# A change to a kernel

A Trainium2 kernel in raw Bass for eight cores. Each change is traced through the code before it is run; then its result is given, and at the end why.

## The inputs

From the reference program:

~~~python
D_MODEL = 1024
BATCH = 1
SEQ = 512
DEPTH = 1
SSD_EXPAND = 2
SSD_D_INNER = SSD_EXPAND * D_MODEL
SSD_HEAD_DIM = 64
SSD_HEADS = SSD_D_INNER // SSD_HEAD_DIM
SSD_GROUPS = 4
SSD_HEADS_PER_GROUP = SSD_HEADS // SSD_GROUPS
SSD_STATE = 128
SSD_CONV = 4
SSD_CHUNK = 128
SSD_BC = SSD_GROUPS * SSD_STATE
SSD_XBC = SSD_D_INNER + 2 * SSD_BC
SSD_IN = SSD_D_INNER + SSD_XBC + SSD_HEADS
SGU_WIDTH = D_MODEL
SGU_GROUPS = 8
SGU_GROUP_DIM = SGU_WIDTH // SGU_GROUPS
SGU_CHUNK = 128
SGU_IN = 2 * SGU_WIDTH
N_BRANCH = 2
GATE_IN = N_BRANCH * D_MODEL
IN_COLS = SSD_IN + SGU_IN + GATE_IN
MIX_WIDTH = SSD_D_INNER + SGU_WIDTH
D_FF = 2816
FFN_CONV = 3
NORM_EPS = 1e-6
LN_EPS = 1e-5
kernel_name = "hybrid_ssd_sgu_convffn_block"
~~~

The reference program's inputs, by name, type and shape, before any split over the cores:

~~~text
x: float32 [1, 512, 1024]
norm1_w: float32 [1, 1024]
w_in: float32 [1, 1024, 9248]
b_gate: float32 [1, 2048]
conv_a_w: float32 [1, 4, 3072]
conv_a_b: float32 [1, 3072]
dt_bias: float32 [1, 32]
a_log: float32 [1, 32]
d_skip: float32 [1, 32]
ssd_norm_w: float32 [1, 2048]
uv_b: float32 [1, 2048]
v_ln_w: float32 [1, 1024]
v_ln_b: float32 [1, 1024]
w_spatial: float32 [1, 8, 128, 128]
b_spatial: float32 [1, 8, 128]
w_branch: float32 [1, 3072, 1024]
w_out: float32 [1, 1024, 1024]
norm2_w: float32 [1, 1024]
w_up: float32 [1, 1024, 5632]
conv_f_w: float32 [1, 3, 5632]
conv_f_b: float32 [1, 5632]
w_down: float32 [1, 2816, 1024]
final_norm_w: float32 [1024]
~~~

## The kernel

This version passes the check below. Parts that the changes do not touch are left out, as marked.

~~~python
from contextlib import ExitStack
import numpy as np
import concourse.bass as bass
from concourse import mybir
F32 = mybir.dt.float32
F32R = mybir.dt.float32r
ALU = mybir.AluOpType
ACT = mybir.ActivationFunctionType
CORES = 8
P = 128
W = 512
D = 1024
S = 512
NT = S // P
KD = D // P
DI = 2048
NH, HD, NG = 32, 64, 4
# ... lines 18 to 20 left out
KF = FF // P
# ... lines 22 to 24 left out
ROWS = OWN + HALO
WIN = S - ROWS
CW = ROWS + 4
# ... lines 28 to 31 left out
BLOCK4 = 4 * ROWS
NORM_EPS, LN_EPS = 1e-6, 1e-5
Z0, X0, B0, C0, DT0 = 0, DI, 2 * DI, 2 * DI + 512, 2 * DI + 1024
# ... lines 35 to 38 left out
C_CFB = C_CFW + 132
C_UB = C_CFB + 44
C_GA, C_GB, C_SKIP = C_UB + 8, C_UB + 16, C_UB + 24
# ... lines 42 to 50 stand in the diff
ORDER += [f"down{FG - 2}", f"down{FG - 1}"]
U = {name: n for n, name in enumerate(ORDER)}
NU = len(ORDER)
SPLIT = ["B0", "B1"] + [f"X{j}{half}" for j in range(NG) for half in range(2)] + ["V00", "V01", "V10", "V11"]
WARM_UP = 9
FIRST, SECOND = slice(0, 2 * W), slice(2 * W, 4 * W)
QUARTERS = [slice(i * W, (i + 1) * W) for i in range(4)]
# ... lines 58 to 70 stand in the diff
        self.eng, self.sem, self.k = eng, sem, 0
    def mark(self, ins):
# ... lines 73 to 79 left out
def build_program(nc):
# ... lines 81 to 94 left out
    with ExitStack() as ctx:
        def sb(name, shape, dt=F32):
            return ctx.enter_context(nc.sbuf_tensor(name, shape, dt))
        def sem(name):
            return ctx.enter_context(nc.semaphore(name))
# ... lines 100 to 106 left out
        ident = sb("ident", [P, P])
        upto = sb("upto", [P, P])
        after = sb("after", [P, P])
# ... lines 110 to 127 left out
        xs = sb("xs", [P, 4, S])
        xw = sb("xw", [P, PT, W])
        bc = sb("bc", [P, PT, NG, ROWS])
        seg = sb("seg", [P, NH * ROWS])
# ... lines 132 to 138 left out
        ys = sb("ys", [P, 3, 4, ROWS])
# ... lines 140 to 142 left out
        ut = sb("ut", [P, KD, ROWS])
        ga = sb("ga", [P, KD, ROWS])
        gb = sb("gb", [P, KD, ROWS])
        pacc = sb("pacc", [P, KD, ROWS])
# ... lines 147 to 164 left out
        mt, ht, n2, xt, sqh, ul, qu = (eight(late_part(KD * ROWS)) for _ in range(7))
        row_diag = late_part(ROWS)[0:ROWS, :]
        y_diag = late_part(ROWS)[0:ROWS, :]
# ... lines 168 to 182 left out
        rows_of = lambda k: nwin[:, k, CW - ROWS:CW]
# ... lines 184 to 187 left out
        narrow = ctx.enter_context(nc.psum_tensor("narrow", [P, 2, W], F32))
        aux = ctx.enter_context(nc.psum_tensor("aux", [P, 2, W], F32))
        ssq_bank = narrow[:, 0, 0:2 * NT + 2].rearrange("p (t i) -> p t i", i=2)
        rb_bank = narrow[:, 1, :]
        bank = lambda job: aux[:, J[job] % 2, :]
        bank4 = lambda job: four(bank(job)[:, 0:BLOCK4])
        nbank = lambda g: narrow[:, NARROW.index(g) % 2, :]
        nbank4 = lambda g: four(nbank(g)[:, 0:BLOCK4])
# ... lines 196 to 199 left out
        quarters_used, units_done = sem("quarters_used"), sem("units_done")
        wide_free = [sem(f"wide_free{i}") for i in range(4)]
        narrow_free = [sem(f"narrow_free{i}") for i in range(2)]
        aux_ready = sem("aux_ready")
# ... lines 204 to 216 left out
        scaled, first_tap, conv_ready, silu_ready = (sem("scaled"), sem("first_tap"), sem("conv_ready"),
                                                     sem("silu_ready"))
        skip_ready = sem("skip_ready")
        cwin_ready, m_ready = sem("cwin_ready"), sem("m_ready")
# ... lines 221 to 227 stand in the diff
        down_done, down_moved = sem("down_done"), sem("down_moved")
        out_sq, out_sum, weighted, stored = sem("out_sq"), sem("out_sum"), sem("weighted"), sem("stored")
        final = [sem(f"final{c}") for c in range(2)]
        dve_steps, pool_steps = sem("dve_steps"), sem("pool_steps")
        def wait_loaded(eng, u, kk=0):
            if u < 2:
                eng.wait_ge(quarter_in[4 * u + kk], 16)
            else:
                eng.wait_ge(loaded[u % LOADS], 16 * (u // LOADS + (1 if u % LOADS > 1 else 0)))
# ... lines 237 to 242 left out
        def wait_bank(eng, job):
            eng.wait_ge(aux_ready, J[job] + 1)
        def wait_end(eng, group):
            eng.wait_ge(units_done, ENDS[group] + 1)
        free_bank = lambda job: aux_free[J[job] % 2]
        free_narrow = lambda g: narrow_free[NARROW.index(g) % 2]
        def wait_freed(eng, job):
            eng.wait_ge(free_bank(job), J[job] // 2 + 1)
        def wait_taken(eng, group):
            eng.wait_ge(free_narrow(group), NARROW.index(group) // 2 + 1)
# ... lines 253 to 257 left out
        def _(sp_eng):
            sp_eng.dma_start(par[:, :], chan).then_inc(par_in, 16)
            for u in range(NU):
# ... lines 261 to 267 left out
                elif u >= HALVED:
                    sp_eng.dma_start(loaded_unit(u)[:, FIRST], units[u, :, FIRST]).then_inc(half_in[u - HALVED], 16)
                    sp_eng.dma_start(loaded_unit(u)[:, SECOND], units[u, :, SECOND]).then_inc(loaded[u % LOADS], 16)
                else:
                    sp_eng.dma_start(loaded_unit(u), units[u]).then_inc(loaded[u % LOADS], 16)
                if u == 0:
                    sp_eng.dma_start(wdt, w_dt).then_inc(wdt_in, 16)
                if u == 1:
                    sp_eng.dma_start(valid[:, :], valid_in).then_inc(small_in, 16)
                    sp_eng.dma_start(flat(heads), heads_in.rearrange("a n -> (a n)")
# ... lines 278 to 284 stand in the diff
                    sp_eng.dma_start(sp2.rearrange("p g t -> p (g t)"), sp_in[1, 0:64]).then_inc(late_in, 16)
                    sp_eng.dma_start(bsp.rearrange("p g t -> p (g t)"),
                                     sb_in.partition_broadcast(P)).then_inc(late_in, 16)
                if u == U["V11"] + LOADS:
                    sp_eng.dma_start(xt.rearrange("p g t -> p (g t)"), x_win).then_inc(xt_in, 16)
                if u == U["pb00"] + LOADS:
                    wait_bank(sp_eng, f"off{NG - 1}")
# ... lines 292 to 347 left out
        def _(act):
            A = nc.scalar.activation
            GELU = ACT.Gelu_apprx_tanh
            nxt = [0]
            def hi_to(last):
                while nxt[0] < min(last, 4 * len(SPLIT)):
                    q = nxt[0]
                    u, kk = U[SPLIT[q // 4]], q % 4
                    if q >= HIGHS:
                        wait_quarter_used(act, q - HIGHS)
                    wait_loaded(act, u, kk)
                    A(high(q), loaded_unit(u)[:, QUARTERS[kk]], ACT.Copy).then_inc(hi_ready, 1)
                    nxt[0] += 1
            col = lambda c: par[:, c:c + 1]
            def first_taps(n, tile):
                if n >= 2:
                    wait_bank(act, f"xt{n - 2}{PT}")
                    act.wait_ge(skip_ready, n - 1)
                elif n == 1:
                    wait_bank(act, f"cb{PT}")
                for f in range(4):
# ... lines 369 to 376 stand in the diff
            A(warm[:, :], minus_half[:, 0:1], ACT.Copy)
            hi_to(1)
            act.wait_ge(par_in, 16)
            for k in range(KD):
                act.wait_ge(x_in[k], 16)
                A(th(k, 0, S), xk(k), ACT.Copy, scale=col(C_N1 + k)).then_inc(t1_hi, 1)
                hi_to(min(k + 2, 6))
                if 0 < k <= POOL_SQUARES:
                    A(sq(k - 1), xk(k - 1), ACT.Square).then_inc(squares, 1)
# ... lines 386 to 393 left out
            def z_rows(j):
                wait_end(act, f"z{j}")
                if j >= 2:
                    act.wait_ge(ys_ready, j - 1)
                    act.wait_ge(y_sq, j - 1)
                A(zs[:, j % 2, :, :], nbank4(f"z{j}"), ACT.Silu).then_inc(free_narrow(f"z{j}"), 1)
            def per_channel(name, c, dst, bias, function):
                g = f"{name}{c}"
                wait_end(act, g)
                for f in range(4):
# ... lines 404 to 438 stand in the diff
                    act.wait_ge(ys_ready, 1)
                elif j > 1:
                    act.wait_ge(sq_added, j - 1)
                A(decay[:, :, :], bank4(f"e{j}"), ACT.Exp).then_inc(free_bank(f"e{j}"), 1)
            def square_y(j):
                act.wait_ge(gated, j + 1)
                A((decay if j else sqacc)[:, :, :], zs[:, j % 2, :, :], ACT.Square).then_inc(y_sq, 1)
# ... lines 446 to 451 stand in the diff
                    per_channel("gb", 0, gb, C_GB, ACT.Sigmoid)
                    per_channel("gb", 1, gb, C_GB, ACT.Sigmoid)
# ... lines 454 to 469 stand in the diff
                cut = slice(c * W, (c + 1) * W)
                act.wait_ge(units_done, U[f"V{c}1"] + 1)
                if c == 0:
                    act.wait_ge(m_ready, NG)
                A(vb[:, cut], wide[64:P, 2 * c + 1, :], ACT.Copy).then_inc(vb_low, 1)
                for i, v in enumerate((va, vb)):
                    act.wait_ge(v_sum, 2 * c + i + 1)
                    A(v[:, cut], v[:, cut], GELU).then_inc(wide_free[2 * c + i], 1)
# ... lines 478 to 485 stand in the diff
            square_h(0)
            square_h(1)
            wait_bank(act, "hrow")
            A(row_scale, bank("hrow")[:, 0:ROWS], ACT.Copy).then_inc(rows_ready, 1)
            for i in range(FG):
                act.wait_ge(f_conv, i + 1)
                A(cv[:, i % 2, 0:2, :], cv[:, i % 2, 0:2, :], ACT.Silu).then_inc(f_silu, 1)
            for c in range(2):
                act.wait_ge(down_done, c + 1)
                A(down_low[:, c * W:(c + 1) * W], wide[OWN:2 * OWN, c, :], ACT.Copy).then_inc(down_moved, 1)
# ... lines 496 to 504 left out
        def _(dve):
# ... lines 506 to 508 left out
            def lo_to(last):
                while nxt[0] < min(last, 4 * len(SPLIT)):
                    q = nxt[0]
                    u, part = U[SPLIT[q // 4]], QUARTERS[q % 4]
                    dve.wait_ge(hi_ready, q + 1)
                    V.tensor_tensor(low_unit(u)[:, part], loaded_unit(u)[:, part], high(q).bitcast(F32),
                                    ALU.subtract).then_inc(lo_ready, 1)
                    nxt[0] += 1
# ... lines 517 to 549 left out
            for k in range(KD):
                V.scalar_tensor_tensor(nwin[:, k, :], xk(k)[:, S - CW:S], col(C_N1 + k), rb[:, S - CW:S], ALU.mult,
                                       ALU.mult).then_inc(rows_normed, 1)
            lo_to(11)
            def norm_rows(n, u):
# ... lines 555 to 563 stand in the diff
                                dve.wait_ge(first_tap, 4 * n + f + 1)
                            else:
                                st.wait(last[f])
                            ins = V.scalar_tensor_tensor(xs[:, f, back:S], wide[:, f, 0:S - back],
                                                         col(C_CAW + 24 * (3 - back) + tile + f), xs[:, f, back:S],
                                                         ALU.mult, ALU.add)
                            if back < 3:
                                last[f] = st.mark(ins)
                            else:
                                ins.then_inc(conv_ready, 1)
# ... lines 574 to 582 left out
            for i in range(1, 4):
                ins = V.tensor_tensor(dpre, parts[:, :, i, :], dpre, ALU.add)
                if i < 3:
                    st.link(ins)
                else:
# ... lines 588 to 594 stand in the diff
            def c_tap(tap):
                for f in range(4):
# ... lines 597 to 600 left out
                    else:
                        st.wait(last[f])
# ... lines 603 to 605 left out
                    else:
                        ins.then_inc(free_narrow("C"), 1)
            c_tap(3)
            c_tap(2)
            dve.wait_ge(dt_exp, 1)
# ... lines 611 to 616 stand in the diff
            st.link(V.tensor_tensor(adt[:, :, :], adt[:, :, :], dex, ALU.mult))
            lo_to(14)
            dve.wait_ge(dt_ln, 1)
            st.link(V.tensor_tensor(dln, dln, adt[:, :, :], ALU.subtract))
            st.link(V.scalar_tensor_tensor(dt[:, :, :], dpre, 0.0, dln, ALU.max, ALU.add))
            st.link(V.tensor_tensor(dt[:, :, :], dt[:, :, :],
                                    valid[:, 0:NT].unsqueeze(2).to_broadcast([P, NT, NH]), ALU.mult))
# ... lines 624 to 636 stand in the diff
                dve.wait_ge(silu_ready, 4 * j + 8)
                if j:
                    dve.wait_ge(ys_ready, j)
                V.tensor_tensor(skipped[:, :, :], xs[:, :, WIN:S], cols(C_SKIP + 4 * j), ALU.mult).then_inc(skip_ready, 1)
            def turned_x(j, t):
                wait_bank(dve, f"xt{j}{t}")
                if t == 0 and j:
                    wait_bank(dve, f"off{j - 1}")
                if t == PT and j:
                    wait_bank(dve, f"yd{j - 1}")
                if t == 0 and j == 0:
                    dve.wait_ge(wgt_ready, 1)
                w = (wgt[:, t, j * HG:(j + 1) * HG] if t < PT else dt[:, PT, j * HG:(j + 1) * HG])
                V.tensor_tensor(by_head(xw[:, t, :] if t < PT else xwin[:, :]), by_head(bank(f"xt{j}{t}")),
                                per_head(w, P), ALU.mult).then_inc(free_bank(f"xt{j}{t}"), 1)
            def scan(j):
# ... lines 653 to 657 left out
                V.tensor_tensor(decay[:, :, :], bank4(f"off{j}"), decay[:, :, :],
                                ALU.mult).then_inc(free_bank(f"off{j}"), 1)
                st.wait(k1)
                wait_freed(dve, f"off{j}")
                V.tensor_tensor(tmp[:, :, :], tmp[:, :, :], decay[:, :, :], ALU.add).then_inc(free_bank(f"yd{j}"), 1)
                wait_freed(dve, f"yd{j}")
                wait_taken(dve, f"z{j}")
# ... lines 665 to 671 stand in the diff
                dve.wait_ge(y_sq, j + 1)
                if j > 1:
# ... lines 674 to 705 stand in the diff
                if c == 0:
                    dve.wait_ge(m_ready, NG)
                    dve.wait_ge(bias_in_place, 16)
                V.scalar_tensor_tensor(va[:, cut], wide[:, 2 * c, :], rst[:, PT:PT + 1], v_bias[:, cut], ALU.mult,
                                       ALU.add).then_inc(v_sum, 1)
                dve.wait_ge(vb_low, c + 1)
                st.link(V.tensor_tensor(vb[:, cut], wide[0:64, 2 * c + 1, :], vb[:, cut], ALU.add))
                V.scalar_tensor_tensor(vb[:, cut], vb[:, cut], rst[0:64, NT:NT + 1], v_bias[0:64, cut], ALU.mult,
                                       ALU.add).then_inc(v_sum, 1)
            two_tiles = ((va, P), (vb, 64))
            def v_stats(c):
                for i, (v, n) in enumerate(two_tiles):
# ... lines 718 to 731 stand in the diff
            st.wait(v_stats(1))
            for i, (v, n) in enumerate(two_tiles):
# ... lines 734 to 747 stand in the diff
                st.link(V.tensor_tensor(half(qu, c), half(qu, c), half(bsp, c), ALU.add))
                k = st.mark(V.tensor_tensor(half(qu, c), half(qu, c), half(ut, c), ALU.mult))
            st.wait(k)
            def gated_mix(c):
                wait_bank(dve, f"mix{c}")
# ... lines 753 to 782 stand in the diff
                wait_end(dve, f"wo{c}")
                V.tensor_tensor(half(ht, c), nbank4(f"wo{c}"), half(xt, c), ALU.add).then_inc(h_done, 1)
                dve.wait_ge(h_done, c + 1)
                V.tensor_tensor(half(n2, c), half(ht, c), cols(C_N2 + 4 * c), ALU.mult).then_inc(free_narrow(f"wo{c}"), 1)
            wait_bank(dve, "hsq")
            V.tensor_scalar(msy[0:ROWS, 3:4], bank("hsq")[0:ROWS, 0:1], 1.0 / D, NORM_EPS, ALU.mult,
                            ALU.add).then_inc(free_bank("hsq"), 1)
            dve.wait_ge(rst_ready, 4)
            st.link(V.tensor_tensor(rsy[0:ROWS, 5:6], rsy[0:ROWS, 3:4], valid[0:ROWS, NT:NT + 1], ALU.mult))
            V.tensor_scalar(row_diag, ident[0:ROWS, 0:ROWS], rsy[0:ROWS, 5:6], None, ALU.mult).then_inc(r2_ready, 1)
            dve.wait_ge(rows_ready, 1)
            def conv_up(i):
# ... lines 795 to 797 left out
                per_channel = lambda c: (par[:, c:c + 2 * KF].rearrange("p (a k) -> p a k", a=2)[:, :, 2 * i:2 * i + 2]
                                         .unsqueeze(3).to_broadcast([P, 2, 2, OWN]))
                wait_end(dve, f"up{i}")
                rows = scaled_rows[:, i % 2, :, :]
# ... lines 802 to 835 left out
        def _(pe):
            MM = nc.tensor.matmul
            turn = nc.tensor.transpose
            n_job = [0]
            def job(name):
                n = n_job[0]
                assert JOBS[n] == name, (JOBS[n], name)
                if n >= 2:
                    pe.wait_ge(aux_free[n % 2], n // 2)
# ... lines 845 to 853 stand in the diff
                    if group == 0:
                        pe.wait_ge(t1_lo, k + 1)
                    for f in range(4):
                        if half == 0 and kk == 0 and group:
# ... lines 858 to 860 left out
                        first, last = half == 0 and kk == 0, half == 1 and kk == 3
# ... lines 862 to 864 left out
                    if kk == 3:
                        ins.then_inc(units_done, 1)
                    else:
                        ins.then_inc(quarters_used, 1)
                    between(kk)
            def open_narrow(name):
# ... lines 871 to 895 stand in the diff
            b_dt = job("dt")
            def beside_b(half):
                def between(kk):
                    k = 4 * half + kk
                    if kk == 3:
                        pe.wait_ge(wdt_ready, 1)
                        for i in range(4):
                            ins = MM(b_dt[32 * i:32 * i + 32, :], wdt[:, 4 * half + i, :], xk(4 * half + i), start=half == 0,
                                     stop=half == 1)
                        if half:
                            ins.then_inc(aux_ready, 1)
                    if k == 5:
                        pe.wait_ge(dve_steps, KD - 1)
                        for t in range(NT + 1):
                            at_t = t * P if t < NT else VB
                            ins = MM(ssq_bank[:, t, :], sq(0)[:, at_t:at_t + P], ones[:, 0:2], start=True, stop=True)
                        ins.then_inc(ssq_ready, 1)
                    if k == 6:
                        pe.wait_ge(diag_ready, NT)
                        MM(rb_bank, ones[:, :], diag[:, :], start=True, stop=True).then_inc(rb_ready, 1)
# ... lines 916 to 927 left out
            ins.then_inc(aux_ready, 1)
            def b_rows(t):
                if t == 0:
                    pe.wait_ge(silu_ready, 4)
                    pe.wait_ge(cwin_ready, 1)
                b = job(f"cb{t}")
                for g in range(NG):
# ... lines 935 to 942 stand in the diff
                cut = b[:, t * NH:(t + 1) * NH]
                ins = MM(cut, after[:, :], adt[:, t, :], start=True, stop=t == PT - 1)
                for t2 in range(t + 1, PT):
                    ins = MM(cut, ones[:, :], adt[:, t2, :], start=False, stop=t2 == PT - 1)
            ins.then_inc(aux_ready, 1)
            def segments(c):
                b = job(f"seg{c}")
                pe.wait_ge(vseg_ready, c + 1)
                MM(b[:, 0:BLOCK4], after[:, :], vseg(c).rearrange("p a r -> p (a r)"), start=True,
                   stop=True).then_inc(aux_ready, 1)
            def decay_rows(j):
                b = job(f"e{j}")
                for h in range(HG):
                    t, f = h % 2, h // 2
                    n = j * HG + h
# ... lines 958 to 972 stand in the diff
                if j == 0:
# ... lines 974 to 980 left out
                ins.then_inc(aux_ready, 1)
                b = job(f"yd{j}")
                wait_freed(pe, f"xt{j}{PT}")
                pe.wait_ge(m_ready, j + 1)
                for h in range(HG):
                    i, f = h % 2, h // 2
# ... lines 987 to 1031 stand in the diff
                        pe.wait_ge(both_ready, 2)
                    wl = low_unit(u)[:, QUARTERS[kk]]
                    opens, closes = half == 0 and kk == 0, half == 1 and kk == 3
                    MM(first, th(k, VA, VA + P), high(q), start=opens, stop=False)
# ... lines 1036 to 1040 left out
                    if opens:
                        ins = MM(second[0:64, :], th(k, VB, VA), wl, start=False, stop=False)
                    if kk == 3:
                        ins.then_inc(units_done, 1)
# ... lines 1045 to 1066 stand in the diff
                for i, (v, s) in enumerate(((va, sp), (vb, sp2))):
                    for g in range(4):
                        for t in range(2):
                            at_d = (4 * c + g) * P + t * 64
# ... lines 1071 to 1079 stand in the diff
                    ins = MM(b[0:ROWS, 0:2], src[:, k, :], ones[:, 0:2], start=k == 0, stop=k == n - 1)
                ins.then_inc(aux_ready, 1)
            def row(name, src):
                b = job(name)
# ... lines 1084 to 1096 stand in the diff
                pe.wait_ge(m_done, q + 1)
                for c in range(2):
                    window(f"wo{c}", U[f"wo{c}{q}"], q == 0, q == 1, lambda kk: mt[:, 4 * q + kk, :])
# ... lines 1100 to 1110 left out
            def down_unit(d):
                u = U[f"down{d}"]
                last = d == KF // 2 - 1
# ... lines 1114 to 1168 left out
def kernel(x, norm1_w, w_in, b_gate, conv_a_w, conv_a_b, dt_bias, a_log, d_skip, ssd_norm_w, uv_b, v_ln_w, v_ln_b,
# ... lines 1170 to 1174 left out
    tiles = lambda a: np.asarray(a).reshape(-1, P).T
# ... lines 1176 to 1217 left out
~~~

## The check

Each version is built for the chip and then run in the instruction-level simulator with its race detector on. The run must end, and the outputs must be finite and agree with the reference within bounds. A version can fail by a data race, a semaphore race, a deadlock, NaN or inf, wrong values, a read of memory that it has not written, or a refusal by the build. The simulator fills memory that was never written with NaN and refuses most reads of bytes that still belong to an earlier tile.

## Change 1, to the kernel above

~~~diff
--- before.py
+++ after.py
@@ -42,9 +42,9 @@
 C_LNW, C_LNB = C_SKIP + 16, C_SKIP + 24
 NPAR = C_LNB + 8
 FG = KF // 2
-ORDER = ["B0", "B1", "C0", "C1", "z00", "z01", "X00", "X01", "u00", "u01", "u10", "u11", "z10", "z11", "X10", "X11",
-         "gb00", "gb01", "gb10", "gb11", "z20", "z21", "X20", "X21", "ga00", "ga01", "ga10", "ga11", "z30", "z31",
-         "pa00", "pa10", "X30", "X31", "pa01", "pa11", "V00", "V01", "V10", "V11", "pa02", "pa12", "pa03", "pa13",
+ORDER = ["B0", "B1", "C0", "C1", "z00", "z01", "X00", "u00", "X01", "u01", "u10", "u11", "z10", "X10", "z11", "X11",
+         "gb00", "gb01", "gb10", "gb11", "z20", "X20", "z21", "X21", "ga00", "ga01", "ga10", "ga11", "z30", "X30", "z31",
+         "X31", "pa00", "pa10", "pa01", "pa11", "V00", "V01", "pa02", "V10", "pa12", "V11", "pa03", "pa13",
          "pb00", "pb01", "pb10", "pb11", "wo00", "wo10", "wo01", "wo11", "up0:0", "up1:0", "up0:1", "up1:1"]
 for _i in range(2, FG):
     ORDER += [f"up{_i}:0", f"up{_i}:1", f"down{_i - 2}"]
@@ -58,13 +58,13 @@
 HALVED = NU - 2
 POOL_SQUARES = 6
 LOADS, HIGHS = 12, 4
-NARROW = ["C", "z0", "u0", "u1", "z1", "gb0", "gb1", "z2", "ga0", "ga1", "z3", "pa00", "pa10", "pa01", "pa11",
-          "pa02", "pa12", "pa03", "pa13", "pb0", "pb1", "wo0", "wo1"] + [f"up{i}" for i in range(FG)]
-ENDS = {g: U[g] if g.startswith("pa") else U[f"{g}:1"] if g.startswith("up") else U[f"{g}1"] for g in NARROW}
+NARROW = ["C", "z0", "u0", "u1", "z1", "gb0", "gb1", "z2", "ga0", "ga1", "z3", "pa0", "pa1",
+          "pb0", "pb1", "wo0", "wo1"] + [f"up{i}" for i in range(FG)]
+ENDS = {g: U[f"{g}3"] if g.startswith("pa") else U[f"{g}:1"] if g.startswith("up") else U[f"{g}1"] for g in NARROW}
 JOBS = ["dt", "dtt"] + [f"cb{t}" for t in range(NT)] + ["sums"] + [f"seg{c}" for c in range(8)]
 for _j in range(NG):
     JOBS += [f"e{_j}"] + [f"xt{_j}{t}" for t in range(NT)] + [f"off{_j}", f"yd{_j}"]
-JOBS += ["r0", "r1", "mix0", "mix1", "ysq", "yrow", "hsq", "hrow"]
+JOBS += ["r0", "r1", "ysq", "mix0", "yrow", "mix1", "hsq", "hrow"]
 J = {name: n for n, name in enumerate(JOBS)}
 class Steps:
     def __init__(self, eng, sem):
@@ -221,7 +221,7 @@
         gated, ys_ready, y_sq, sq_added = sem("gated"), sem("ys_ready"), sem("y_sq"), sem("sq_added")
         sp_ready, v_ready, yb_ready, bias_in_place = sem("sp_ready"), sem("v_ready"), sem("yb_ready"), sem("bias_in_place")
         both_ready, vb_low, v_sum = sem("both_ready"), sem("vb_low"), sem("v_sum")
-        y_diag_ready, gates_scaled = sem("y_diag_ready"), sem("gates_scaled")
+        y_diag_ready = sem("y_diag_ready")
         m_done, h_done, n2_ready, h_sq = sem("m_done"), sem("h_done"), sem("n2_ready"), sem("h_sq")
         r2_ready, rows_ready = sem("r2_ready"), sem("rows_ready")
         f_conv, f_silu, f_prod = sem("f_conv"), sem("f_silu"), sem("f_prod")
@@ -278,7 +278,7 @@
                                      .partition_broadcast(P)).then_inc(small_in, 16)
                 if u == U["B1"] + LOADS:
                     sp_eng.dma_start(v_bias[:, :], bias_in.partition_broadcast(P)).then_inc(bias_in_place, 16)
-                if u == U["V10"] + LOADS:
+                if u == U["V01"] + LOADS:
                     wait_bank(sp_eng, f"xt{NG - 1}{PT}")
                     sp_eng.wait_ge(skip_ready, NG)
                     sp_eng.dma_start(sp.rearrange("p g t -> p (g t)"), sp_in[0]).then_inc(late_in, 16)
@@ -369,8 +369,8 @@
                     act.wait_ge(scaled, 4 * n + f + 1)
                     A(xs[:, f, :], wide[:, f, :], ACT.Identity, bias=col(C_CAB + tile + f),
                       scale=col(C_CAW + 72 + tile + f)).then_inc(first_tap, 1)
-            def silus(n):
-                for f in range(4):
+            def silus(n, tiles=range(4)):
+                for f in tiles:
                     act.wait_ge(conv_ready, 4 * n + f + 1)
                     A(xs[:, f, :], xs[:, f, :], ACT.Silu).then_inc(silu_ready, 1)
             act.wait_ge(consts, 6)
@@ -404,35 +404,30 @@
                     ins = A(dst[:, 4 * c + f, :], nbank4(g)[:, f, :], function, bias=col(bias + 4 * c + f))
                 ins.then_inc(free_narrow(g), 1)
             z_rows(0)
-            hi_to(13)
             act.wait_ge(dt_pre, 1)
             A(dex, du, ACT.Exp).then_inc(dt_exp, 1)
-            hi_to(14)
+            hi_to(13)
             act.wait_ge(dt_one, 1)
             A(dln, du, ACT.Ln).then_inc(dt_ln, 1)
-            hi_to(16)
+            hi_to(14)
             wait_taken(act, "C")
             A(cwin[:, :, :], cwin[:, :, :], ACT.Silu).then_inc(cwin_ready, 1)
             for t in range(PT):
+                hi_to(15 + t)
                 wait_bank(act, f"cb{t}")
                 A(bc[:, t, :, :], bank4(f"cb{t}"), ACT.Copy).then_inc(free_bank(f"cb{t}"), 1)
-                hi_to(17 + t)
             hi_to(20)
             first_taps(1, 0)
             wait_bank(act, "sums")
             A(er[:, :, :], bank("sums")[:, 0:PT * NH].rearrange("p (t h) -> p t h", t=PT),
               ACT.Exp).then_inc(free_bank("sums"), 1)
-            def decays(first):
-                for c in range(first, first + 4):
-                    wait_bank(act, f"seg{c}")
-                    A(seg[:, c * BLOCK4:(c + 1) * BLOCK4], bank(f"seg{c}")[:, 0:BLOCK4],
-                      ACT.Exp).then_inc(free_bank(f"seg{c}"), 1)
-            decays(0)
+            for c in range(8):
+                wait_bank(act, f"seg{c}")
+                A(seg[:, c * BLOCK4:(c + 1) * BLOCK4], bank(f"seg{c}")[:, 0:BLOCK4],
+                  ACT.Exp).then_inc(free_bank(f"seg{c}"), 1)
             per_channel("u", 0, ut, C_UB, GELU)
-            decays(4)
             per_channel("u", 1, ut, C_UB, GELU)
             silus(1)
-            z_rows(1)
             def decay_rows(j):
                 wait_bank(act, f"e{j}")
                 if j == 1:
@@ -446,6 +441,8 @@
             for j in range(1, NG):
                 hi_to(8 * j + 13)
                 decay_rows(j - 1)
+                hi_to(8 * j + 19)
+                z_rows(j)
                 hi_to(8 * j + 20)
                 first_taps(j + 1, 4 * j)
                 if j == 1:
@@ -454,16 +451,19 @@
                 elif j == 2:
                     per_channel("ga", 0, ga, C_GA, ACT.Sigmoid)
                     per_channel("ga", 1, ga, C_GA, ACT.Sigmoid)
-                silus(j + 1)
+                if j < NG - 1:
+                    silus(j + 1)
+                else:
+                    silus(NG, (0, 1))
+                    hi_to(8 * NG + 14)
+                    silus(NG, (2, 3))
+                    hi_to(8 * NG + 16)
                 square_y(j - 1)
                 if j == 2:
                     act.wait_ge(t1_lo, KD)
                     for i in range(2):
                         A(vboth[:, :, 64 * i:64 * i + 64], t1[:, i, :].rearrange("p (k s) -> p k s", k=KD)[:, :, VB:VA],
                           ACT.Copy).then_inc(both_ready, 1)
-                if j < NG - 1:
-                    z_rows(j + 1)
-            hi_to(8 * NG + 13)
             decay_rows(NG - 1)
             hi_to(8 * NG + 20)
             def v_rows(c):
@@ -478,8 +478,8 @@
                     if c == 0 and i == 1:
                         hi_to(8 * NG + 24)
             v_rows(0)
+            square_y(NG - 1)
             v_rows(1)
-            square_y(NG - 1)
             def square_h(c):
                 act.wait_ge(h_done, c + 1)
                 A(sqh[:, 4 * c:4 * c + 4, :], ht[:, 4 * c:4 * c + 4, :], ACT.Square).then_inc(h_sq, 1)
@@ -555,9 +555,11 @@
                 dve.wait_ge(units_done, u + 1)
                 for f in range(4):
                     V.tensor_tensor(wide[:, f, :], wide[:, f, :], rb[:, :], ALU.mult).then_inc(scaled, 1)
-            def taps(n, tile):
+            def taps(n, tile, beside=0):
                 last = [None] * 4
                 for pair in ((0, 1), (2, 3)):
+                    if pair == (2, 3):
+                        lo_to(beside)
                     for back in (1, 2, 3):
                         for f in pair:
                             if back == 1:
@@ -588,7 +590,6 @@
                     ins.then_inc(free_bank("dtt"), 1)
             wait_freed(dve, "dtt")
             V.scalar_tensor_tensor(du, dpre, -1.0, dpre, ALU.mult, ALU.min).then_inc(dt_pre, 1)
-            lo_to(13)
             wait_end(dve, "C")
             cps = nbank("C")[:, 0:4 * CW].rearrange("p (f n) -> p f n", f=4)
             last = [None] * 4
@@ -611,6 +612,7 @@
             V.tensor_scalar(du, dex, 1.0, None, ALU.add).then_inc(dt_one, 1)
             c_tap(1)
             c_tap(0)
+            lo_to(13)
             dve.wait_ge(dt_one, 1)
             st.link(V.scalar_tensor_tensor(dex, du, 1.0, dex, ALU.subtract, ALU.subtract))
             st.link(V.reciprocal(adt[:, :, :], du))
@@ -624,13 +626,13 @@
             dve.wait_ge(a_exp, 1)
             V.scalar_tensor_tensor(adt[:, :, :], dt[:, :, :], -1.0, all_tiles(heads[:, 1, :]), ALU.mult,
                                    ALU.mult).then_inc(adt_ready, 1)
-            lo_to(19)
+            lo_to(18)
             wait_bank(dve, f"cb{PT}")
             V.tensor_tensor(cbm[:, :, :], bank4(f"cb{PT}"), over_heads(upto[:, WIN_AT:P]),
                             ALU.mult).then_inc(free_bank(f"cb{PT}"), 1)
-            lo_to(20)
+            lo_to(19)
             norm_rows(1, U["X01"])
-            taps(1, 0)
+            taps(1, 0, 20)
             wait_freed(dve, "sums")
             V.tensor_tensor(wgt[:, :, :], er[:, :, :], dt[:, 0:PT, :], ALU.mult).then_inc(wgt_ready, 1)
             def skip(j):
@@ -665,7 +667,7 @@
                 V.tensor_tensor(zs[:, j % 2, :, :], tmp[:, :, :], zs[:, j % 2, :, :], ALU.mult).then_inc(gated, 1)
                 dve.wait_ge(gated, j + 1)
                 if j == 3:
-                    wait_end(dve, "pa10")
+                    dve.wait_ge(units_done, U["pa10"] + 1)
                 V.tensor_tensor(ys[:, j % 3, :, :], zs[:, j % 2, :, :], cols(C_SN + 4 * j),
                                 ALU.mult).then_inc(ys_ready, 1)
             def add_y_square(j):
@@ -674,32 +676,27 @@
                     dve.wait_ge(sq_added, j - 1)
                 V.tensor_tensor(sqacc[:, :, :], sqacc[:, :, :], decay[:, :, :], ALU.add).then_inc(sq_added, 1)
             half = lambda t, c: t[:, 4 * c:4 * c + 4, :]
-            def branch_a(c, q):
-                g = f"pa{c}{q}"
-                wait_end(dve, g)
-                if q == 0:
-                    V.tensor_copy(half(pacc, c), nbank4(g)).then_inc(free_narrow(g), 1)
-                else:
-                    wait_taken(dve, f"pa{c}{q - 1}")
-                    V.tensor_tensor(half(pacc, c), nbank4(g), half(pacc, c), ALU.add).then_inc(free_narrow(g), 1)
-            lo_to(21)
             skip(0)
-            lo_to(24)
             for j in range(1, NG):
-                for t in range(NT):
-                    turned_x(j - 1, t)
-                    lo_to(8 * j + 17 + t)
+                lo_to(8 * j + 14)
+                turned_x(j - 1, 0)
+                lo_to(8 * j + 15)
+                turned_x(j - 1, 1)
+                lo_to(8 * j + 16)
+                turned_x(j - 1, 2)
+                lo_to(8 * j + 17)
+                turned_x(j - 1, 3)
+                lo_to(8 * j + 19)
                 norm_rows(j + 1, U[f"X{j}1"])
-                taps(j + 1, 4 * j)
+                taps(j + 1, 4 * j, 8 * j + 20)
+                if j == NG - 1:
+                    lo_to(8 * NG + 14)
                 scan(j - 1)
+                if j == NG - 1:
+                    lo_to(8 * NG + 16)
                 skip(j)
                 if j > 1:
                     add_y_square(j - 1)
-                lo_to(8 * j + 21)
-                if j > 1:
-                    for c in range(2):
-                        branch_a(c, j - 2)
-                lo_to(8 * j + 24)
             def v_rows(c):
                 cut = slice(c * W, (c + 1) * W)
                 dve.wait_ge(units_done, U[f"V{c}1"] + 1)
@@ -718,14 +715,15 @@
                     dve.wait_ge(wide_free[2 * c + i], 1)
                     k = st.mark(V.bn_stats(bns[0:n, i, c, :], v[0:n, c * W:(c + 1) * W]))
                 return k
-            lo_to(8 * NG + 20)
-            v_rows(0)
-            lo_to(8 * NG + 21)
             for t in range(NT):
                 turned_x(NG - 1, t)
-                lo_to(8 * NG + 22 + t)
+                lo_to(8 * NG + 17 + t)
+            v_rows(0)
+            lo_to(8 * NG + 23)
+            scan(NG - 1)
+            lo_to(8 * NG + 24)
             v_stats(0)
-            scan(NG - 1)
+            add_y_square(NG - 1)
             v_rows(1)
             for c in range(2):
                 k = st.mark(V.tensor_tensor(half(ul, c), half(ut, c), cols(C_LNW + 4 * c), ALU.mult))
@@ -734,14 +732,12 @@
                 st.link(V.bn_aggr(bna[0:n, i, :], bns[0:n, i, :, :].rearrange("p a b -> p (a b)")))
             st.link(V.tensor_scalar(msy[:, 1:2], bna[:, 0, 1:2], 1.0, LN_EPS, ALU.mult, ALU.add))
             V.tensor_scalar(msy[0:64, 2:3], bna[0:64, 1, 1:2], 1.0, LN_EPS, ALU.mult, ALU.add).then_inc(msq_ready, 1)
-            add_y_square(NG - 1)
             dve.wait_ge(rst_ready, 2)
             for i, (v, n) in enumerate(two_tiles):
                 V.tensor_scalar(v[0:n, :], v[0:n, :], bna[0:n, i, 0:1], rsy[0:n, 1 + i:2 + i], ALU.subtract,
                                 ALU.mult).then_inc(v_ready, 1)
             dve.wait_ge(late_in, 48)
             for c in range(2):
-                branch_a(c, 2)
                 wait_bank(dve, f"r{c}")
                 V.tensor_tensor(half(qu, c), bank4(f"r{c}"), cols(C_LNB + 4 * c), ALU.mult).then_inc(free_bank(f"r{c}"), 1)
                 wait_freed(dve, f"r{c}")
@@ -753,30 +749,29 @@
                 V.tensor_tensor(mixed, bank4(f"mix{c}"), half(ul, c), ALU.mult).then_inc(free_bank(f"mix{c}"), 1)
                 wait_freed(dve, f"mix{c}")
                 V.tensor_tensor(half(qu, c), half(qu, c), mixed, ALU.add).then_inc(yb_ready, 1)
-            branch_a(0, 3)
-            gated_mix(0)
-            dve.wait_ge(yb_ready, 1)
-            gated_mix(1)
-            branch_a(1, 3)
+            for c in range(2):
+                wait_end(dve, f"pa{c}")
+                wait_taken(dve, f"ga{c}")
+                V.tensor_tensor(half(pacc, c), nbank4(f"pa{c}"), half(ga, c), ALU.mult).then_inc(free_narrow(f"pa{c}"), 1)
             wait_bank(dve, "ysq")
             V.tensor_scalar(msy[0:ROWS, 0:1], bank("ysq")[0:ROWS, 0:1], 1.0 / DI, NORM_EPS, ALU.mult,
                             ALU.add).then_inc(free_bank("ysq"), 1)
+            gated_mix(0)
             dve.wait_ge(rst_ready, 3)
             V.tensor_scalar(y_diag, ident[0:ROWS, 0:ROWS], rsy[0:ROWS, 0:1], None, ALU.mult).then_inc(y_diag_ready, 1)
+            dve.wait_ge(yb_ready, 1)
+            gated_mix(1)
             wait_bank(dve, "yrow")
-            wait_taken(dve, "ga1")
-            V.tensor_tensor(ga[:, :, :], ga[:, :, :], bank("yrow")[:, 0:ROWS].unsqueeze(1).to_broadcast([P, KD, ROWS]),
+            for c in range(2):
+                wait_taken(dve, f"pa{c}")
+            V.tensor_tensor(pacc[:, :, :], pacc[:, :, :], bank("yrow")[:, 0:ROWS].unsqueeze(1).to_broadcast([P, KD, ROWS]),
                             ALU.mult).then_inc(free_bank("yrow"), 1)
-            wait_freed(dve, "yrow")
-            wait_taken(dve, "pa13")
-            wait_taken(dve, "pa03")
-            V.tensor_tensor(pacc[:, :, :], pacc[:, :, :], ga[:, :, :], ALU.mult).then_inc(gates_scaled, 1)
             for c in range(2):
                 wait_end(dve, f"pb{c}")
                 wait_taken(dve, f"gb{c}")
                 V.tensor_tensor(half(gb, c), nbank4(f"pb{c}"), half(gb, c), ALU.mult).then_inc(free_narrow(f"pb{c}"), 1)
                 wait_taken(dve, f"pb{c}")
-                dve.wait_ge(gates_scaled, 1)
+                wait_freed(dve, "yrow")
                 V.tensor_tensor(half(mt, c), half(gb, c), half(pacc, c), ALU.add).then_inc(m_done, 1)
             dve.wait_ge(xt_in, 16)
             for c in range(2):
@@ -845,9 +840,10 @@
                 n_job[0] += 1
                 return aux[:, n % 2, :]
             weights = lambda u, kk, w0, w1: loaded_unit(u)[:, kk * W + w0:kk * W + w1]
-            def by_channels(n, between=lambda kk: None):
+            def by_channels(n, between=lambda kk: None, before=lambda kk: None):
                 u, half, group = U[SPLIT[n]], n % 2, n // 2
                 for kk in range(4):
+                    before(kk)
                     k = 4 * half + kk
                     q = 4 * n + kk
                     pe.wait_ge(lo_ready, q + 1)
@@ -871,25 +867,36 @@
                 n = NARROW.index(name)
                 if n >= 2:
                     pe.wait_ge(narrow_free[n % 2], n // 2)
+            def window_part(name, u, kk, first, last, rows, n=ROWS):
+                if kk == 0:
+                    if first:
+                        open_narrow(name)
+                    wait_loaded(pe, u)
+                o = nbank(name)
+                for f in range(4):
+                    for t in range(2):
+                        ins = MM(o[t * 64:(t + 1) * 64, f * n:(f + 1) * n],
+                                 weights(u, kk, f * P + t * 64, f * P + (t + 1) * 64), rows(kk),
+                                 start=first and kk == 0 and f == 0, stop=last and kk == 3 and f == 3)
+                if kk == 3:
+                    ins.then_inc(units_done, 1)
             def window(name, u, first, last, rows, n=ROWS, between=lambda kk: None):
-                if first:
-                    open_narrow(name)
-                o = nbank(name)
-                wait_loaded(pe, u)
                 for kk in range(4):
-                    for f in range(4):
-                        for t in range(2):
-                            ins = MM(o[t * 64:(t + 1) * 64, f * n:(f + 1) * n],
-                                     weights(u, kk, f * P + t * 64, f * P + (t + 1) * 64), rows(kk),
-                                     start=first and kk == 0 and f == 0, stop=last and kk == 3 and f == 3)
-                    if kk == 3:
-                        ins.then_inc(units_done, 1)
+                    window_part(name, u, kk, first, last, rows, n)
                     between(kk)
             def project(name, half, between=lambda kk: None):
                 window(name, U[f"{name}{half}"], half == 0, half == 1, lambda kk: rows_of(4 * half + kk), ROWS, between)
+            def beside(name, half):
+                return lambda kk: window_part(name, U[f"{name}{half}"], kk, half == 0, half == 1,
+                                              lambda kk: rows_of(4 * half + kk))
             def branch_a(c, q):
                 pe.wait_ge(ys_ready, q + 1)
-                window(f"pa{c}{q}", U[f"pa{c}{q}"], True, True, lambda kk: ys[:, q % 3, kk, :])
+                window(f"pa{c}", U[f"pa{c}{q}"], q == 0, q == 3, lambda kk: ys[:, q % 3, kk, :])
+            def branch_a_beside(c, q):
+                def part(kk):
+                    pe.wait_ge(ys_ready, q + 1)
+                    window_part(f"pa{c}", U[f"pa{c}{q}"], kk, q == 0, q == 3, lambda kk: ys[:, q % 3, kk, :])
+                return part
             pe.wait_ge(consts, 9)
             for _ in range(WARM_UP):
                 MM(wide[:, 0, 0:P], ones[:, :], ident[:, :], start=True, stop=True)
@@ -935,8 +942,8 @@
                     ins = MM(b[:, g * ROWS:(g + 1) * ROWS], xs[:, g, t * P:(t + 1) * P], cwin[:, g, :], start=g == 0,
                              stop=g == NG - 1)
                 ins.then_inc(aux_ready, 1)
-            by_channels(2)
-            by_channels(3, b_rows)
+            by_channels(2, lambda kk: b_rows(kk - 2) if kk > 1 else None)
+            by_channels(3, lambda kk: b_rows(kk + 2) if kk < 2 else None, beside("u0", 0))
             b = job("sums")
             pe.wait_ge(adt_ready, 1)
             for t in range(PT):
@@ -958,15 +965,13 @@
                     ins = MM(b[t * 64:(t + 1) * 64, f * ROWS:(f + 1) * ROWS],
                              adt[:, PT, n:n + 1].to_broadcast([P, 64]), upto[:, WIN_AT:P], start=f == 0, stop=f == 3)
                 ins.then_inc(aux_ready, 1)
-            def places(j):
-                def between(t):
-                    if t == 0:
-                        pe.wait_ge(silu_ready, 4 * (j + 2))
-                    b = job(f"xt{j}{t}")
-                    for f in range(4):
-                        ins = turn(b[:, f * P:(f + 1) * P], xs[:, f, t * P:(t + 1) * P], ident[:, :])
-                    ins.then_inc(aux_ready, 1)
-                return between
+            def place_rows(j, t):
+                if t == 0:
+                    pe.wait_ge(silu_ready, 4 * (j + 2))
+                b = job(f"xt{j}{t}")
+                for f in range(4):
+                    ins = turn(b[:, f * P:(f + 1) * P], xs[:, f, t * P:(t + 1) * P], ident[:, :])
+                ins.then_inc(aux_ready, 1)
             def scan(j):
                 b = job(f"off{j}")
                 wait_freed(pe, f"xt{j}2")
@@ -987,45 +992,47 @@
                     ins = MM(b[i * 64:(i + 1) * 64, f * ROWS:(f + 1) * ROWS], xwin[:, h * HD:(h + 1) * HD], mm[:, h, :],
                              start=f == 0, stop=f == 3)
                 ins.then_inc(aux_ready, 1)
-            project("u0", 0)
             project("u0", 1, segments)
             project("u1", 0, lambda kk: segments(4 + kk))
             project("u1", 1)
-            project("z1", 0)
-            project("z1", 1)
-            at_second = lambda f, j: lambda kk: f(j) if kk == 1 else None
-            by_channels(4, at_second(decay_rows, 0))
-            by_channels(5, places(0))
-            project("gb0", 0)
-            scan(0)
-            project("gb0", 1)
-            project("gb1", 0)
-            project("gb1", 1)
-            project("z2", 0)
-            project("z2", 1)
-            by_channels(6, at_second(decay_rows, 1))
-            by_channels(7, places(1))
-            project("ga0", 0)
-            scan(1)
-            project("ga0", 1)
-            project("ga1", 0)
-            project("ga1", 1)
-            project("z3", 0)
-            project("z3", 1)
+            def first_half(j):
+                def between(kk):
+                    if kk == 1:
+                        decay_rows(j)
+                    elif kk > 1:
+                        place_rows(j, kk - 2)
+                return between
+            def second_half(j):
+                def between(kk):
+                    if kk < 2:
+                        place_rows(j, kk + 2)
+                    elif kk == 3:
+                        scan(j)
+                return between
+            by_channels(4, first_half(0), beside("z1", 0))
+            by_channels(5, second_half(0), beside("z1", 1))
+            for c in range(2):
+                project(f"gb{c}", 0)
+                project(f"gb{c}", 1)
+            by_channels(6, first_half(1), beside("z2", 0))
+            by_channels(7, second_half(1), beside("z2", 1))
+            for c in range(2):
+                project(f"ga{c}", 0)
+                project(f"ga{c}", 1)
+            by_channels(8, first_half(2), beside("z3", 0))
+            by_channels(9, second_half(2), beside("z3", 1))
             branch_a(0, 0)
             branch_a(1, 0)
-            by_channels(8, at_second(decay_rows, 2))
-            by_channels(9, places(2))
             branch_a(0, 1)
-            scan(2)
             branch_a(1, 1)
-            def v_unit(c, half, between=lambda kk: None):
+            def v_unit(c, half, between=lambda kk: None, before=lambda kk: None):
                 u, n = U[f"V{c}{half}"], 10 + 2 * c + half
                 first, second = wide[:, 2 * c, :], wide[:, 2 * c + 1, :]
                 if half == 0:
                     for i in range(2):
                         pe.wait_ge(conv_ready, 4 * NG + 2 * c + i + 1)
                 for kk in range(4):
+                    before(kk)
                     k, q = 4 * half + kk, 4 * n + kk
                     pe.wait_ge(lo_ready, q + 1)
                     if (c, k) == (0, 0):
@@ -1045,22 +1052,20 @@
                     else:
                         ins.then_inc(quarters_used, 1)
                     between(kk)
-            v_unit(0, 0, at_second(decay_rows, 3))
-            v_unit(0, 1)
-            v_unit(1, 0, places(NG - 1))
-            scan(NG - 1)
+            v_unit(0, 0, lambda kk: decay_rows(NG - 1) if kk == 1 else None)
+            v_unit(0, 1, lambda kk: place_rows(NG - 1, kk))
+            v_unit(1, 0, lambda kk: scan(NG - 1) if kk == 2 else None, branch_a_beside(0, 2))
             def spatial_rows(c):
                 b = job(f"r{c}")
                 pe.wait_ge(sp_ready, 1)
                 side = lambda t: t[:, 4 * c:4 * c + 4, :].rearrange("p g t -> p (g t)")
                 MM(b[:, 0:BLOCK4], ones[:, :], side(sp), start=True, stop=False)
                 MM(b[:, 0:BLOCK4], ones[0:64, :], side(sp2), start=False, stop=True).then_inc(aux_ready, 1)
-            v_unit(1, 1)
-            branch_a(0, 2)
+            v_unit(1, 1, before=branch_a_beside(1, 2))
+            branch_a(0, 3)
             spatial_rows(0)
-            branch_a(1, 2)
             spatial_rows(1)
-            branch_a(0, 3)
+            branch_a(1, 3)
             def mix(c):
                 b = job(f"mix{c}")
                 pe.wait_ge(v_ready, 2)
@@ -1071,9 +1076,6 @@
                             ins = MM(b[t * 64:(t + 1) * 64, g * ROWS:(g + 1) * ROWS], v[:, at_d:at_d + 64],
                                      s[:, 4 * c + g, :], start=g == 0 and i == 0, stop=g == 3 and i == 1)
                 ins.then_inc(aux_ready, 1)
-            mix(0)
-            mix(1)
-            branch_a(1, 3)
             def square_sums(name, src, n):
                 b = job(name)
                 for k in range(n):
@@ -1084,13 +1086,15 @@
                 MM(b[:, 0:ROWS], ones[0:ROWS, :], src, start=True, stop=True).then_inc(aux_ready, 1)
             pe.wait_ge(sq_added, NG - 1)
             square_sums("ysq", sqacc, 4)
+            mix(0)
+            pe.wait_ge(y_diag_ready, 1)
+            row("yrow", y_diag)
+            mix(1)
             def branch_b(c, q):
                 pe.wait_ge(yb_ready, q + 1)
                 window(f"pb{c}", U[f"pb{c}{q}"], q == 0, q == 1, lambda kk: qu[:, 4 * q + kk, :])
             branch_b(0, 0)
             branch_b(0, 1)
-            pe.wait_ge(y_diag_ready, 1)
-            row("yrow", y_diag)
             branch_b(1, 0)
             branch_b(1, 1)
             for q in range(2):
~~~

### Trace

1. Hunks, in order.
 - ORDER interleaves z/X, u/X and pa/V units.
 - NARROW, ENDS and JOBS: one group each for `pa0` and `pa1`, with `ysq` before `mix0` and `yrow` before `mix1`.
 - `gates_scaled` is dropped.
 - The SP load of `sp` is keyed on V01.
 - ACT: `silus` takes a tile list, the `hi_to` points move, `z_rows(j)` moves behind `decay_rows(j - 1)`, to just before `first_taps(j + 1)`, and `square_y(3)` moves between the V halves.
 - DVE: `taps` calls `lo_to` between pairs, the `lo_to` points move, `branch_a` goes, the V/scan order changes, and pacc is formed from PSUM × ga.
 - PE: `before` callbacks, `window_part`, first/second-half callbacks and a new tail order.

2. Does `units_done` still match U? New indices: X00 6, u00 7, X01 8, u01 9, z10 12, X10 13, z11 14, X11 15, gb 16–19, z20 20, X20 21, z21 22, X21 23, ga 24–27, z30 28, X30 29, z31 30, X31 31, pa00 32, pa10 33, pa01 34, pa11 35, V00 36, V01 37, pa02 38, V10 39, pa12 40, V11 41, pa03 42, pa13 43. `before(kk)` runs first, so u00's kk=3 increment precedes X01's; likewise z10/X10, pa02/V10 and pa12/V11. PE calls `branch_a` as (0,0), (1,0), (0,1), (1,1), which is 32–35. Every count agrees.

3. Do the jobs meet `assert JOBS[n] == name`? dt, dtt, then cb0 and cb1 in X00 (kk 2, 3), cb2 and cb3 in X01 (kk 0, 1). Then sums, seg0–3 in u01, seg4–7 in u10. e0 comes at X10 kk=1, xt00 and xt01 at kk 2, 3, xt02 and xt03 at X11 kk 0, 1, and off0, yd0 at kk 3. For j=3: e3 at V00 kk 1, xt30–33 in V01, off3/yd3 at V10 kk 2. The tail is r0 43, r1 44, ysq 45, mix0 46, yrow 47, mix1 48, hsq 49, hrow 50. PE issues exactly that.

4. Can the X0 stage lock? Lo q needs hi q, which needs quarter q-4 used. DVE has lo 0–10 by `lo_to(11)`. PE runs q8, q9, q10, then `b_rows(0)` waits on `cwin_ready`. ACT: `dt_pre`, Exp, `hi_to(13)` (needs q8), `dt_one`, Ln, `hi_to(14)` (needs q9), `wait_taken C`, silu. DVE frees C before its moved `lo_to(13)`. No edge returns to q11.
 `hi_to(15)` needs q10, marked before cb0. `hi_to(16)` needs q11, whose lo is in `lo_to(12)`. `hi_to(17)` needs q12, before cb2. DVE `lo_to(14)` needs hi 13, which ACT issues right after Ln. `lo_to(18)` needs q13 used; `lo_to(19)` needs q14. `hi_to(20)` needs q15, whose lo is in `lo_to(18)`. The chain drains.

5. Is the low buffer safe with changed unit parity (X00 and X01 are both even)? The definition of `low_unit` is left out. Even if both map to one slot, lo 12 overwrites lo 8 only after `hi_ready` 13, which required quarter 8 used. That orders even a one-unit low buffer.

6. Middle trip, j=1 into 2. z1 (n=4) opens on `narrow_free[0] >= 2`: C and u0. ACT frees u0 after seg7, and seg7 is in u10, which opens on z0 only; so no cycle. gb1 (n=6) needs z1, freed by ACT `z_rows(1)`, reached after `hi_to(27)`; q26 needs q22 in X11. PE gets there because xt02 needs xt00 freed and xt03 needs xt01 freed. DVE's `lo_to(22)` needs q17 used before e0, then `turned_x(0,0)`, `lo_to(23)` (q18), `turned_x(0,1)`, `lo_to(24)` (q19). Each precedes the PE job that needs it. z2 needs gb0, ga0 needs gb1, ga1 needs z2, z3 needs ga0; ACT meets these in that order.

7. Does `z_rows(j)` in its new place overwrite zs? z2 uses slot 0 and waits `ys_ready >= 1`, `y_sq >= 1`. Both come from iteration 1 (DVE scan(0), ACT `square_y(0)`). z3 waits for 2 and 2, from iteration 2. The slot is protected and no wait points forward.

8. Last trip, j=3. PE: q32, q33, e2, q34, xt20, q35, xt21, q36, xt22, q37, xt23, q38, q39, off2/yd2, pa00, pa10, pa01, pa11, V00. pa0 (n=11) needs ga1 freed; pa1 (n=12) needs z3 freed, by ACT before `first_taps(4)`. V00 waits `conv_ready` 17 and 18, the first pair of taps.
 DVE `lo_to(46)` precedes scan(2), while e3 needs off2 freed by scan(2). Is that a cycle? Lo 45 needs hi 45, which needs q41. q41 is marked before e3's job, and ACT's `hi_to(46)` waits only for tiles 0 and 1. So `lo_to(46)` finishes, scan(2) frees off2 and yd2, e3 runs, q42 and q43 follow, and `hi_to(48)` passes. `silus(NG, (2, 3))` waits for `conv_ready` 20, already given before `lo_to(46)`.

9. V stage. xt31 needs e3 freed: ACT `decay_rows(3)` wants `sq_added >= 2`, from `add_y_square(2)`, which needs `y_sq` 3 after `hi_to(48)`. All of it is reachable. Lo 48–51 need q44–47, each used before its `place_rows`. DVE `v_rows(0)` then waits for unit V01.
 ACT gelus both tiles, then hi 52–55. DVE `lo_to(55)` needs q50, marked before PE's scan(3). pa02 waits `ys_ready` 3, given by scan(2). DVE scan(3) writes ys slot 0 after `units_done >= 34`, so pa00 and pa10 have read it. Hi 55 needs q51, which follows PE scan(3); PE scan(3)'s printed waits (xt freed, `m_ready` 4) need nothing from DVE scan(3). `square_y(3)` waits `gated` 4; `add_y_square(3)` waits `y_sq` 4. No loop.

10. Do pa0 and pa1 disturb each other's partial sums? They sit in narrow banks 1 and 0. `start` falls only at q=0, kk=0, f=0, once on partitions 0–63 and once on 64–127. As the Trainium skill states, `first_mm` clears only its bank and the quadrants written, so wide and aux matmuls in between leave them alone. pb0 waits `narrow_free[1] >= 6` and pb1 `narrow_free[0] >= 7`, which include the pa reads. No second engine reads a pa bank before unit 42 or 43 ends.

11. Tail. PE: pa03, r0, r1, pa13, ysq, mix0, yrow, mix1. DVE: v_ready, r0, r1, pa0, pa1, ysq, `gated_mix(0)`, y_diag, `gated_mix(1)`, yrow. ysq needs r0 freed, mix0 r1, yrow ysq, mix1 mix0; all come earlier in DVE's order. The pacc multiply has one PSUM input and waits `wait_taken ga{c}`. The yrow product waits both `pa{c}`. mt waits `wait_freed yrow`, which replaces `gates_scaled`. Those read-after-writes are covered.

12. Does the earlier `sp` load hit live bytes? xt33 follows all xs transposes, and skip(3) is the last xs reader shown on DVE. The aliases of sp, sp2 and bsp are left out. ul, qu, y_diag and xt still start after V11, and scan(3)'s matmuls lie before V11 as earlier; matmuls complete in program order.

13. Weighing: no fault follows from the printed lines. The riskiest new order is `lo_to(46)` ahead of scan(2), closed by q41 being marked before `decay_rows(3)`. The riskiest new access is pacc across yrow, closed by `wait_freed(dve, "yrow")`. What remains is hidden Pool code and aliases. The forecast is a pass.

Verdict before the run: it passes the check (chance of passing: 84 in 100).

### Result

The version passed the check. It also gave the right result on a Trainium2 chip.

## Why change 1 passed

A near version deadlocked:

~~~text
DeadlockException: Deadlock detected!
simulate(): machine quiescent with 25 timeline(s) still parked — deadlock:
  core 0 I-1822: parked on SemWait { wait: SyncWait { sync_type: semaphore, id: 130, ant_name: Some("narrow_free0"), wait_mode: sem_ge_imm, wait_value: Some(1), wait_reg: None }, receive_overhead_ns: 12 }
  core 0 I-265: parked on SemWait { wait: SyncWait { sync_type: semaphore, id: 167, ant_name: Some("adt_ready"), wait_mode: sem_ge_imm, wait_value: Some(1), wait_reg: None }, receive_overhead_ns: 35 }
[cut]
~~~

From that version to this one (the hunks that bear on the fault; 3 others are left out):

~~~diff
--- before.py
+++ after.py
@@ -43,5 +43,5 @@
 NPAR = C_LNB + 8
 FG = KF // 2
-ORDER = ["B0", "B1", "C0", "C1", "z00", "z01", "u00", "X00", "u01", "X01", "u10", "u11", "z10", "X10", "z11", "X11",
+ORDER = ["B0", "B1", "C0", "C1", "z00", "z01", "X00", "u00", "X01", "u01", "u10", "u11", "z10", "X10", "z11", "X11",
          "gb00", "gb01", "gb10", "gb11", "z20", "X20", "z21", "X21", "ga00", "ga01", "ga10", "ga11", "z30", "X30", "z31",
          "X31", "pa00", "pa10", "pa01", "pa11", "V00", "V01", "pa02", "V10", "pa12", "V11", "pa03", "pa13",
@@ -592,5 +591,4 @@
             wait_freed(dve, "dtt")
             V.scalar_tensor_tensor(du, dpre, -1.0, dpre, ALU.mult, ALU.min).then_inc(dt_pre, 1)
-            lo_to(13)
             wait_end(dve, "C")
             cps = nbank("C")[:, 0:4 * CW].rearrange("p (f n) -> p f n", f=4)
@@ -615,4 +613,5 @@
             c_tap(1)
             c_tap(0)
+            lo_to(13)
             dve.wait_ge(dt_one, 1)
             st.link(V.scalar_tensor_tensor(dex, du, 1.0, dex, ALU.subtract, ALU.subtract))
@@ -944,6 +943,6 @@
                              stop=g == NG - 1)
                 ins.then_inc(aux_ready, 1)
-            by_channels(2, lambda kk: b_rows(kk - 2) if kk > 1 else None, beside("u0", 0))
-            by_channels(3, lambda kk: b_rows(kk + 2) if kk < 2 else None, beside("u0", 1))
+            by_channels(2, lambda kk: b_rows(kk - 2) if kk > 1 else None)
+            by_channels(3, lambda kk: b_rows(kk + 2) if kk < 2 else None, beside("u0", 0))
             b = job("sums")
             pe.wait_ge(adt_ready, 1)
~~~

The tightest place is narrow bank 0 at the X0 stage. `C` and `u0` have NARROW indices 0 and 2, so `open_narrow("u0")` waits for `narrow_free[0]` to reach 1, which DVE gives on the last C tap.

In the near version `beside("u0", 0)` ran before quarter 8, and DVE's `lo_to(13)` stood before `wait_end(dve, "C")`. `lo_to(13)` needs `hi_ready` 13. ACT's copy of quarter 12 needs quarter 8 used, since `HIGHS` is 4. PE would use quarter 8 only after C was freed. That closes PE, DVE and ACT into a ring. I-1822, parked on `narrow_free0` at value 1, matches the PE wait. The `adt_ready` wait is likely downstream, because DVE signals it later. The message does not name the ring.

The passing version removes two edges: `u00` opens before quarter 12, after quarters 8 to 11, and `lo_to(13)` follows `c_tap(0)`. C's release, through `dt_pre`, Exp and `dt_exp`, then needs no quarter from 12 on. Either edit alone appears to cut this ring; neither alone was run. The deciding rule, that an engine's queue holds at an unmet wait while another needs its later work, is read from the code; the message shows the stall.

The trace in hindsight. The forecast was right. Step 4 decided it: "DVE frees C before its moved `lo_to(13)`". It followed that release against quarters 8 to 11, but it never quoted the wait of `open_narrow("u0")` before quarter 12, the new consumer of the release. Step 6 starts the bank checks at z1, so u0's own opening goes unexamined. The recount confirms unit indices 6 to 43, job indices 43 to 50, and the quarter numbers of steps 4, 8 and 9. Step 5 rested on the left-out `low_unit`, step 12 on left-out aliases, and step 13 names unseen Pool code. The simulator run and the correct chip result settle those doubts for this version as run.

To carry over. When a matmul group is interleaved into an earlier stage of a PE queue, take the bank wait that opens the group and follow its release back through every earlier wait on the releasing engine, down to the first quarter that PE must still use.
